# A change to a kernel

A Trainium2 kernel in raw Bass. Each change is traced through the code before it is run; then its result is given, and at the end why.

## The inputs

From the reference program:

~~~python
D_MODEL = 2048
BATCH = 1
SEQ = 256
DEPTH = 1
MIX_WIDTH = D_MODEL
RWKV_HEAD_DIM = 64
RWKV_WIDTH = MIX_WIDTH // 2
RWKV_HEADS = RWKV_WIDTH // RWKV_HEAD_DIM
DECAY_LORA = 64
AAA_LORA = 64
GATE_LORA = 160
DIFF_HEAD_DIM = 64
DIFF_V_DIM = 2 * DIFF_HEAD_DIM
DIFF_WIDTH = MIX_WIDTH // 2
DIFF_HEADS = DIFF_WIDTH // DIFF_V_DIM
DIFF_QK_WIDTH = 2 * DIFF_HEADS * DIFF_HEAD_DIM
Q_BLOCK = 128
ROPE_THETA = 10000.0
D_FF = ((8 * D_MODEL // 3 + 255) // 256) * 256
N_BRANCHES = 2
NORM_EPS = 1e-6
RWKV_GN_EPS = 64e-5
SUBLN_EPS = 1e-5
RWKV_SEG_SIZES = (RWKV_WIDTH, RWKV_WIDTH, RWKV_WIDTH, DECAY_LORA, DECAY_LORA, AAA_LORA, AAA_LORA, GATE_LORA)
RWKV_COLS = sum(RWKV_SEG_SIZES)
DIFF_COLS = 2 * DIFF_QK_WIDTH + DIFF_WIDTH
GATE_COLS = N_BRANCHES * D_MODEL
IN_COLS = RWKV_COLS + DIFF_COLS + GATE_COLS
kernel_name = 'hybrid_rwkv7_diffattn_macaron_encoder'
~~~

The reference program's inputs, by name, type and shape:

~~~text
x: float32 [1, 256, 2048]
ffn1_pre_g: float32 [1, 2048]
ffn1_w_gu: float32 [1, 2048, 11264]
ffn1_w_down: float32 [1, 5632, 2048]
ffn1_post_g: float32 [1, 2048]
mix_pre_g: float32 [1, 2048]
w_in: float32 [1, 2048, 10656]
mu_prev: float32 [1, 3488]
mu_next: float32 [1, 3488]
w0: float32 [1, 2, 1024]
w_up: float32 [1, 2, 64, 1024]
a0: float32 [1, 2, 1024]
a_up: float32 [1, 2, 64, 1024]
g_up: float32 [1, 160, 1024]
k_k: float32 [1, 1024]
k_a: float32 [1, 1024]
r_k: float32 [1, 16, 64]
gn_w: float32 [1, 1024]
gn_b: float32 [1, 1024]
lambda_q1: float32 [1, 64]
lambda_k1: float32 [1, 64]
lambda_q2: float32 [1, 64]
lambda_k2: float32 [1, 64]
subln_g: float32 [1, 128]
w_branch_a: float32 [1, 1024, 2048]
w_branch_b: float32 [1, 1024, 2048]
w_out: float32 [1, 2048, 2048]
mix_post_g: float32 [1, 2048]
ffn2_pre_g: float32 [1, 2048]
ffn2_w_gu: float32 [1, 2048, 11264]
ffn2_w_down: float32 [1, 5632, 2048]
ffn2_post_g: float32 [1, 2048]
~~~

## The kernel

This version passes the check below. Parts that the changes do not touch are left out, as marked.

~~~python
import math
from contextlib import ExitStack
import numpy as np
import concourse.bass as bass
from concourse import mybir
F32 = mybir.dt.float32
F32R = mybir.dt.float32r
ALU = mybir.AluOpType
ACT = mybir.ActivationFunctionType
AX = mybir.AxisListType
P = 128
D = 2048
# ... lines 13 to 16 left out
CW = 512
RING = 4
# ... lines 19 to 22 left out
NH = 16
RW = 1024
LORA = 64
GLORA = 160
RCOLS = 3 * RW + 4 * LORA + GLORA
DCOLS = 3 * 1024
# ... lines 29 to 34 stand in the diff
SUBLN_EPS = 1e-5
LAM_INIT = 0.8 - 0.6 * math.exp(-0.3 * 0)
DECAY = math.exp(-0.5)
QSLOTS = 1 + NM * 3 * NC_ + 2 * NC_
IN_CHUNKS = (3, 2, 3, 3, 2, 3, 2, 3, 3, 2, 3, 2, 3, 3, 2, 3)
IN_ROPE, IN_HEADS = 4, (2, 2, 0)
assert 6 + sum(IN_CHUNKS) == 48
# ... lines 42 to 68 left out
def layer(nc, a, out):
# ... lines 70 to 85 left out
    class Pass:
        def __init__(self, chunks, slots, unroll, width, source, pairs=2):
            self.n0, self.q0, self.stride = Pass.n, Pass.q, 2 // pairs
            self.chunks, self.slots, self.unroll, self.width, self.source = chunks, slots, unroll, width, source
            self.turns = chunks // unroll
            assert chunks % unroll == 0
            Pass.n += chunks * slots
            Pass.q += chunks * self.stride
            assert self.turns == 1 or (unroll * slots % RING == 0 and unroll % 2 == 0)
        def end(self, i, u):
            return self.n0 + (i * self.unroll + u + 1) * self.slots
# ... lines 97 to 109 left out
        ps = []
# ... lines 111 to 119 left out
    p_gate = Pass(8, 8, 2, CW, lambda i, u, j: rows_cols(wi, 0, j, RCOLS + DCOLS + (2 * i + u) * CW, CW))
# ... lines 121 to 124 left out
    passes = [p for g in ffn1 for p in g] + [p_lora, p_rw, p_dif, p_gate, p_ya, p_yb, p_out] + [p for g in ffn2 for p in g]
    def scratch(name, shape):
        return nc.dram_tensor(name, shape, F32).ap()
    h_dram = scratch("h_dram", (T, D))
    dif_dram = scratch("dif_dram", (T, DCOLS))
    gate_dram = scratch("gate_dram", (T, 2 * D))
    v_dram = scratch("v_dram", (NPAIR, P, T))
    g_dram = scratch("g_dram", (NPAIR, P, T))
# ... lines 133 to 138 stand in the diff
            return ctx.enter_context(nc.semaphore(name))
        def sb(scope, name, shape, dt=F32):
            return scope.enter_context(nc.sbuf_tensor(name, shape, dt))
        ps = ctx.enter_context(nc.psum_tensor("ps", [P, 8, 512], F32))
        kc = sb(ctx, "kc", [P, K_END])
# ... lines 144 to 146 left out
        raw = sb(ctx, "raw", [P, RING, SB, CW])
        whi = sb(ctx, "whi", [P, RING, SB, CW], F32R)
        wlo = sb(ctx, "wlo", [P, RING, SB, CW], F32R)
# ... lines 150 to 153 left out
        def room(*names):
            scope = ExitStack()
            tiles = [sb(scope, *n) for n in names]
            return scope, tiles
        def ffn_room(tag):
            return room(("h" + tag, [P, NT, D]), ("f" + tag, [P, NT, D]),
# ... lines 160 to 164 left out
        s_proj, (proj, ybuf, lgd, gupa, gupb, sqb, s16, selt1, _, vst, gst) = room(
# ... lines 166 to 170 left out
        s_q, (q, beta, pend) = room(("q", [P, QSLOTS, C]), ("beta", [P, NM, T]), ("pend", [P, NM, NC_]))
        s_rk, (rr, kr, kkn, wup, aup, lwa) = room(
            ("rr", [P, NPAIR, T]), ("kr", [P, NPAIR, T]), ("kkn", [P, NPAIR, T]),
            ("wup", [P, RW]), ("aup", [P, RW]), ("lwa", [P, 2, T]))
        bst, vb1 = (q[:, QSLOTS - 8 + 4 * i:QSLOTS - 4 + 4 * i, :].rearrange("p c t -> p (c t)") for i in range(2))
        s_e, (dst_a, tz, ie, eie, ld, aa, kd, kds, nst) = room(
            ("dst_a", [P, 2, NT, CW]), ("tz", [P, 2, T]), ("ie", [P, 2, T]), ("eie", [P, 3, T]), ("ld", [P, T]), ("aa", [P, T]), ("kd", [P, T]),
# ... lines 178 to 189 stand in the diff
        s_qkv, (qk, va, mg) = room(("qk", [P, NT, 2 * RW]), ("va", [P, NT, RW]), ("mg", [P, D // CW, NT, CW]))
        ra, rb, pa, pb = (mg[:, i, :, :].rearrange("p t c -> p (t c)") for i in range(4))
        s_n, (selt2, bo, gg, osq, o16) = room(
            ("selt2", [NH, NPAIR * P]), ("bo", [P, NPAIR, T]), ("gg", [P, NPAIR, T]), ("osq", [P, 2, T]), ("o16", [NH, 4, T]))
        s_n.close()
        s_t, (qt_, kt_, lamv, lamb, mx, su, pex, am, amt, ov, oj, os_, gbuf, mt) = room(
# ... lines 196 to 204 left out
        landed = [sem(f"landed{s}") for s in range(RING)]
        hi_ready = sem("hi_ready")
        lo_ready = sem("lo_ready")
        slots_used = sem("slots_used")
        pair_free = [sem("pair_free0"), sem("pair_free1")]
        act_link, dve_link, pool_link = sem("act_link"), sem("dve_link"), sem("pool_link")
        id_in, c_in, g1_in, vr_in, par_in = (sem(n) for n in ("id_in", "c_in", "g1_in", "vr_in", "par_in"))
        x_in = [sem(f"x_in{c}") for c in range(D // CW)]
        vr_zero, vec_t, vec_copied, vec_ready = (sem(n) for n in ("vr_zero", "vec_t", "vec_copied", "vec_ready"))
        ss_ready, ms_ready, rstd_ready = (sem(n) for n in ("ss_ready", "ms_ready", "rstd_ready"))
        fs_ready, fg_ready = sem("fs_ready"), sem("fg_ready")
        ut_done, ut_hi, ut_lo = sem("ut_done"), sem("ut_hi"), sem("ut_lo")
        hm_t, ht_hi, ht_lo = sem("hm_t"), sem("ht_hi"), sem("ht_lo")
        gain_in, h_ready, h_saved, h_back, out_done = (sem(n) for n in ("gain_in", "h_ready", "h_saved", "h_back", "out_done"))
        st_out = [sem("st_out0"), sem("st_out1")]
        sh_t, sh_y, shifted, v_out0, v_out1 = (sem(n) for n in ("sh_t", "sh_y", "shifted", "v_out0", "v_out1"))
        lora_act, gd_ready = sem("lora_act"), sem("gd_ready")
        kk_raw, kk_sq, kk_sum, kk_max, kk_sqrt, kk_rec, kk_bc, kk_ready = (
            sem(n) for n in ("kk_raw", "kk_sq", "kk_sum", "kk_max", "kk_sqrt", "kk_rec", "kk_bc", "kk_ready"))
        g_mm, g_st = sem("g_mm"), sem("g_st")
        g_out = [sem("g_out0"), sem("g_out1")]
        za_mm, za_act, ex_in, ex_out, aa_ready, ra_ready, q_ready = (
            sem(n) for n in ("za_mm", "za_act", "ex_in", "ex_out", "aa_ready", "ra_ready", "q_ready"))
# ... lines 228 to 233 stand in the diff
                             "gh_mm", "gh_ready"))
        s_mm, s_ready, o_mm, o_ready = sem("s_mm"), sem("s_ready"), sem("o_mm"), sem("o_ready")
        gn_sum, gn_mean, gn_bc, gn_cent, gn_sq, gn_var, gn_varv, gn_sqrt, gn_rec, gn_bc2, gn_in, ya_y, ya_hi, ya_lo = (
            sem(n) for n in ("gn_sum", "gn_mean", "gn_bc", "gn_cent", "gn_sq", "gn_var", "gn_varv", "gn_sqrt",
                             "gn_rec", "gn_bc2", "gn_in", "ya_y", "ya_hi", "ya_lo"))
        at_in, lam_sum, lam_exp, roped, qt_mm, qt_ready = (
            sem(n) for n in ("at_in", "lam_sum", "lam_exp", "roped", "qt_mm", "qt_ready"))
        sc_mm, mx_ready, ex_p, am_ready, am_t, amt_ready, pv_mm, pv_sq, pv_ms, pv_rs, yb_ready, yb_t, yb_hi, yb_lo = (
            sem(n) for n in ("sc_mm", "mx_ready", "ex_p", "am_ready", "am_t", "amt_ready", "pv_mm", "pv_sq", "pv_ms",
                             "pv_rs", "yb_ready", "yb_t", "yb_hi", "yb_lo"))
        vr_ready, ik_ready = sem("vr_ready"), sem("ik_ready")
        k_in, k_roped = sem("k_in"), sem("k_roped")
        gt_in = [sem("gt_in0"), sem("gt_in1")]
        mg_ready = sem("mg_ready")
        SS = {e: slice(6 * e, 6 * e + 2) for e in range(6)}
        MS = {e: slice(6 * e + 2, 6 * e + 4) for e in range(6)}
        RS = {e: slice(6 * e + 4, 6 * e + 6) for e in range(6)}
        HALF = slice(40, 48)
        QS = slice(48, 56)
        def slot_of(p, u, j):
            return (p.n0 + u * p.slots + j) % RING
        def walk(eng, p, slot, hooks=(), carried=(), skip=0):
            def turn(i, first):
                for k in range(p.unroll * p.slots):
                    if not (first and k < skip):
                        slot(p.n0 + i * (p.unroll * p.slots) + k, i, k // p.slots, k % p.slots)
                    for at, fn in carried if first else ():
                        if at == k:
                            fn()
                    for at, lag, fn in hooks:
                        if at == k and not (first and lag):
                            fn(i - lag)
            turn(0, True)
            if p.turns > 1:
                with eng.Fori(1, p.turns) as i:
                    turn(i, False)
            return [(at, (lambda fn=fn: fn(p.turns - 1))) for at, lag, fn in hooks if lag]
        LEAD = RING - 1
        def in_steps(p, slot, hooks, then, skip=0):
            for n in range(p.chunks * p.slots):
                i, k = divmod(n, p.unroll * p.slots)
                if n >= skip:
                    slot(p.n0 + n, i, k // p.slots, k % p.slots)
                for at, lag, fn in hooks:
                    if at == k and i >= lag:
                        fn(i - lag)
                yield
            for fn in then:
                fn()
                yield
        W_IN = [(p, i, u) for p in (p_lora, p_rw, p_dif) for i in range(p.turns) for u in range(p.unroll)]
        def chunk_steps(chunks, slot, out, then, skip=0):
            late, n = None, 0
            for p, i, u in chunks:
                for j in range(p.slots):
                    if n >= skip:
                        slot(p)(p.n0 + (i * p.unroll + u) * p.slots + j, i, u, j)
# ... lines 291 to 295 left out
            for k, fn in enumerate(then):
                fn()
# ... lines 298 to 300 left out
        def filler(steps):
            def fill(k):
                for _ in range(k):
                    next(steps, None)
            return fill
        def each_chunk(p, fn):
            if p.unroll == 1:
                return [(3, 1, lambda i: fn(i, 0))]
            return [(3, 1, lambda i: fn(i, 1)), (p.slots + 3, 0, lambda i: fn(i, 0))]
# ... lines 310 to 320 left out
        def _(sp):
            for p in passes:
                def load(n, i, u, j, p=p):
                    s = slot_of(p, u, j)
                    if not (isinstance(n, int) and n < RING):
                        sp.wait_ge(lo_ready, n - RING + 1)
# ... lines 327 to 334 left out
        def rope(engine, x_, t, a_, b_, done, before, queue):
# ... lines 336 to 342 left out
            engine.tensor_tensor(xv[:, :, 1, :], av[:, :, 1, :], bv[:, :, 1, :], ALU.add).then_inc(done, 1)
            queue.wait_ge(done, 2 * before + 2)
        @block.scalar
        def _(act):
            links = [0]
            def link(ins):
                links[0] += 1
                ins.then_inc(act_link, 1)
                act.wait_ge(act_link, links[0])
            def split_hi(p):
                def slot(n, i, u, j):
                    s = slot_of(p, u, j)
                    k = p.n0 + u * p.slots + j
                    act.wait_ge(landed[s], i * (16 * p.unroll * p.slots // RING) + 16 * (k // RING + 1))
                    if not (isinstance(n, int) and n < RING):
                        act.wait_ge(slots_used, n - RING + 1)
                    nc.scalar.activation(whi[:, s, :, 0:p.width], raw[:, s, :, 0:p.width], ACT.Copy).then_inc(hi_ready, 1)
                return slot
# ... lines 361 to 371 left out
            def blocks_hi(e, col, k0, k1):
                for k in range(k0, k1):
                    act.wait_ge(ut_done, ut_base(e) + k + 1)
                    bank = ps[:, 4 + k % 4, 0:T]
                    if col is None:
                        nc.scalar.activation(uhi[:, k, :], bank, ACT.Copy).then_inc(ut_hi, 1)
# ... lines 378 to 386 left out
            def chunk_squares(p, nth, F):
                def fn(i, u):
                    c = 2 * i + u
                    act.wait_ge(pair_free[p.pair(u)], p.uses(i, u) + 1)
                    if not (isinstance(c, int) and 4 * nth + c == 0):
                        act.wait_ge(fs_ready, 4 * nth + c)
                    for t in range(NT):
                        last = nc.scalar.activation(F[4][:, t, :], F[1][:, t, bass.ds(c * CW, CW)], ACT.Square,
                                                    accum_out=sm[:, bass.ds(QS.start + 4 * t + c, 1)])
                    last.then_inc(fs_ready, 1)
                return fn
            def feed_forward(w, F, groups, e, following, beside):
                h, f, hthi, htlo, sg, hm, gain = F
                def group(g, gu, dn, carried):
                    f0, f1 = FF_GROUPS[g]
                    fb = w * FFC + f0
                    def silu(i):
                        if not (isinstance(i, int) and gu.uses(i, 1) == 0):
                            act.wait_ge(pair_free[gu.pair(1)], gu.uses(i, 1))
                        act.wait_ge(slots_used, gu.end(i, 0))
# ... lines 407 to 410 left out
                    def h_hi(i):
                        for b in range(2):
                            act.wait_ge(hm_t, 2 * (fb + i) + b + 1)
                            nc.scalar.activation(hthi[:, bass.ds(4 * i + 2 * b, 2), :],
                                                 ps[:, 4 + b, :].rearrange("p (k t) -> p k t", k=2),
                                                 ACT.Copy).then_inc(ht_hi, 1)
                    carried = walk(act, gu, split_hi(gu), [(9, 1, h_hi), (11, 0, silu)], carried,
                                   skip=RING if g == 0 else 0)
                    carried = walk(act, dn, split_hi(dn), each_chunk(dn, chunk_squares(dn, 2 * w, F)) if g else [], carried)
                    return carried
                carried = beside + pre_norm(2 * w, e, F)
                for g, (gu, dn) in enumerate(groups):
                    carried = group(g, gu, dn, carried)
# ... lines 424 to 436 left out
            nc.scalar.activation(vec[:, R_F1:R_F1 + 16], ps[:, 7, 0:16], ACT.Copy).then_inc(vec_copied, 1)
# ... lines 438 to 443 left out
            def vectors_in_place():
                act.wait_ge(vec_t, 2)
                nc.scalar.activation(vec[:, R_MIX:256], ps[:, 4, R_MIX:256], ACT.Copy).then_inc(vec_copied, 1)
# ... lines 447 to 452 left out
            def to_proj(p):
                def fn(i, u):
                    act.wait_ge(slots_used, p.end(i, u))
                    c0 = (RW_COLS[u] if p is p_rw else 6) * CW
                    for t in range(NT):
                        last = nc.scalar.activation(proj[:, t, c0:c0 + p.width],
                                                    ps[:, 2 * p.pair(u) + t, 0:p.width], ACT.Identity, scale=rstd(2, t))
                    last.then_inc(pair_free[p.pair(u)], 1)
                return fn
            def to_stage(p, tile, func, before):
                def fn(i, u):
                    act.wait_ge(slots_used, p.end(i, u))
                    b = p.pair(u)
                    if not (isinstance(i, int) and i + before == 0):
                        act.wait_ge(st_out[b], 16 * i + 16 * before)
                    for t in range(NT):
                        last = nc.scalar.activation(tile[:, b, t, :], ps[:, 2 * b + t, :], func, scale=rstd(2, t))
                    last.then_inc(pair_free[b], 1)
                return fn
# ... lines 472 to 486 left out
            def shift_block(n):
# ... lines 488 to 491 left out
                nc.scalar.activation(ybuf[0:w, n % 2, 1:T + 1], ps[0:w, 4 + n % 2, 0:T], ACT.Copy)
# ... lines 493 to 504 left out
            def store_g(b):
# ... lines 506 to 508 left out
                nc.scalar.activation(gst[:, b % 2, :], ps[:, 6 + b % 2, 0:T], ACT.Copy).then_inc(g_st, 1)
# ... lines 510 to 533 left out
            def stage_out(m):
                act.wait_ge(n_st, m + 1)
                for h in range(2):
                    act.dma_start(n_out_dst[h, m], nst[C * h:C * (h + 1), m % 2, :, :]).then_inc(n_out[m % 2], 16)
            for m in range(NM):
# ... lines 539 to 549 left out
                    act.wait_ge(ra_ready, 2 * m)
                nc.scalar.activation(eie[:, 0:2, :], ie[:, :, :], ACT.Exp)
                nc.scalar.activation(eie[:, 2, :], ie[:, 0, :], ACT.Exp, scale=-1.0).then_inc(ex_out, 1)
                fill(IN_CHUNKS[m])
                if m >= 2:
                    stage_out(m - 2)
# ... lines 556 to 566 stand in the diff
                act.wait_ge(vt_mm, m + 1)
                if m >= 2:
                    act.wait_ge(o_mm, m - 1)
                nc.scalar.activation(sv[C:P, m % 2, :, :], ps[C:P, 2, :].rearrange("p (c v) -> p c v", c=NC_),
                                     ACT.Copy).then_inc(vt_ready, 1)
            def minus_w(m):
                act.wait_ge(w_mm, m + 1)
                nc.scalar.activation(wt[:, m % 2, :, :], ps[:, 3, :].rearrange("p (c v) -> p c v", c=NC_),
                                     ACT.Copy, scale=-1.0).then_inc(w_ready, 1)
            minus_w(0)
            values(0)
            for m in range(NM):
                if m + 1 < NM:
                    minus_w(m + 1)
                    values(m + 1)
                for c in range(NC_ - 1):
                    act.wait_ge(s_mm, 3 * m + c + 1)
                    nc.scalar.activation(sv[0:C, m % 2, c + 1, :], ps[0:C, 6, 0:2 * C], ACT.Copy).then_inc(s_ready, 1)
# ... lines 585 to 591 left out
            for b in range(NPAIR):
                act.wait_ge(ya_y, b + 1)
                nc.scalar.activation(ythi[:, b, :], oc[:, b, :], ACT.Copy).then_inc(ya_hi, 1)
            first_yb = [lambda k=k: split_hi(p_yb)(p_yb.n0 + k, 0, k // 4, k % 4) for k in range(RING)]
            fill = filler(in_steps(p_ya, split_hi(p_ya), [], first_yb, skip=RING))
# ... lines 597 to 599 left out
            for n in range(16):
                act.wait_ge(qt_mm, n + 1)
                dst = (qt_, kt_)[n // 8][:, n % 8, :]
                nc.scalar.activation(dst, ps[:, 4 + n % 4, 0:T], ACT.Copy).then_inc(qt_ready, 1)
# ... lines 604 to 613 left out
            def maps_out(n):
# ... lines 615 to 618 left out
                nc.scalar.activation(amt[:, v:v + 2, :], ps[:, 4 + n % 2, :].rearrange("p (v t) -> p v t", v=2),
                                     ACT.Copy).then_inc(amt_ready, 1)
# ... lines 621 to 662 left out
            carried = walk(act, p_out, split_hi(p_out), each_chunk(p_out, chunk_squares(p_out, 1, F2)),
# ... lines 664 to 670 left out
        def _(dve):
            links = [0]
            def link(ins):
                links[0] += 1
                ins.then_inc(dve_link, 1)
                dve.wait_ge(dve_link, links[0])
# ... lines 677 to 687 left out
            def pre_norm(nth, e):
                def mean_square():
                    dve.wait_ge(ss_ready, NT * (nth + 1))
                    V.tensor_scalar(sm[:, MS[e]], sm[:, SS[e]], 1.0 / D, EPS, ALU.mult, ALU.add).then_inc(ms_ready, 1)
                return [(9, mean_square), (10, lambda: dve.wait_ge(rstd_ready, e + 1))]
            def times_gain(p, nth, F):
                def fn(i, u):
                    c = 2 * i + u
                    dve.wait_ge(fs_ready, 4 * nth + c + 1)
                    dve.wait_ge(gain_in, 16 * (nth + 1))
                    f = F[1][:, :, bass.ds(c * CW, CW)]
                    V.tensor_tensor(f, f, F[6][:, bass.ds(c * CW, CW)].unsqueeze(1).broadcast_to((P, NT, CW)),
                                    ALU.mult).then_inc(fg_ready, 1)
                return fn
            def gain_hooks(p, nth, F):
                fn = times_gain(p, nth, F)
# ... lines 704 to 723 left out
            def post_norm(e, nth, F, weight):
# ... lines 725 to 727 left out
                V.tensor_scalar(sm[:, MS[e]], sm[:, SS[e]], 1.0 / D / weight ** 2, EPS / weight ** 2,
                                ALU.mult, ALU.add).then_inc(ms_ready, 1)
# ... lines 730 to 732 left out
                def h_chunk(c):
                    for t in range(NT):
                        hc = h[:, t, c * CW:(c + 1) * CW]
                        V.scalar_tensor_tensor(out=hc, in0=f[:, t, c * CW:(c + 1) * CW], scalar=rstd(e, t), in1=hc,
                                               op0=ALU.mult, op1=ALU.add).then_inc(h_ready, 1)
                return h_chunk
            def feed_forward(w, F, groups, e, following, beside):
                h, f, hthi, htlo, sg, hm, gain = F
                def group(g, gu, dn, carried):
                    f0, f1 = FF_GROUPS[g]
                    fb = w * FFC + f0
                    def times_up(i):
                        dve.wait_ge(pair_free[gu.pair(0)], gu.uses(i, 0) + 1)
                        dve.wait_ge(slots_used, gu.end(i, 1))
# ... lines 747 to 757 left out
                    def to_f(i, u):
                        dve.wait_ge(slots_used, dn.end(i, u))
# ... lines 760 to 763 left out
                    carried = walk(dve, gu, split_lo(gu), [(3, 1, times_up), (9, 1, h_lo)], carried,
                                   skip=RING if g == 0 else 0)
                    carried = walk(dve, dn, split_lo(dn), each_chunk(dn, to_f) + (gain_hooks(dn, 2 * w, F) if g else []), carried)
                    return carried
                carried = beside + pre_norm(2 * w, e)
                for g, (gu, dn) in enumerate(groups):
                    carried = group(g, gu, dn, carried)
# ... lines 771 to 809 left out
            def shift_block(n):
# ... lines 811 to 817 left out
                V.scalar_tensor_tensor(out=dst, in0=y[:, 2:T + 2], scalar=vec[0:w, R_MUN + j:R_MUN + j + 1], in1=dst,
                                       op0=ALU.mult, op1=ALU.add).then_inc(shifted, 1)
# ... lines 820 to 822 left out
            for c in range(7):
# ... lines 824 to 826 left out
                for i in range(4 if c < 6 else 0):
                    if c == 0 and i == 1:
                        dve.wait_ge(lora_act, 2)
                        link(V.tensor_scalar(lgd[0:32, 1, :], lgd[0:32, 1, :], 0.5, 0.5, ALU.mult, ALU.add))
                        V.tensor_scalar(lgd[:, 0, :], lgd[:, 0, :], 0.5, 0.5, ALU.mult, ALU.add).then_inc(gd_ready, 1)
# ... lines 832 to 844 left out
            link(V.tensor_copy(q[C:P, 0, :], ident[C:P, C:P]))
            dve.wait_ge(kk_ready, NPAIR)
            def n_evac(m):
                dve.wait_ge(n_mm, m + 1)
                if m >= 2:
                    dve.wait_ge(n_out[m % 2], 32 * (m // 2))
                V.tensor_tensor(nst[:, m % 2, :, :], ps[:, 6 + m % 2, 0:T].rearrange("p (c t) -> p c t", c=NC_),
                                kc[:, K_MN:K_M1].unsqueeze(1).broadcast_to((P, NC_, C)), ALU.mult).then_inc(n_st, 1)
# ... lines 853 to 858 left out
            for m in range(NM):
                b, d = m // 2, m % 2
                sgn = slice(None, None, -1) if d else slice(None)
                r_, k_, kk_ = rr[:, b, sgn], kr[:, b, sgn], kkn[:, b, sgn]
                dve.wait_ge(za_act, m + 1)
                link(V.tensor_scalar(ld[:, :], tz[:, 0, :], -0.5 * DECAY, -0.5 * DECAY, ALU.mult, ALU.add))
                if m:
                    dve.wait_ge(ex_out, m)
                link(V.tensor_tensor_scan(ie[:, 0, :], kc[:, K_RESET:K_COS], ld[:, :], 0.0, ALU.mult, ALU.add))
# ... lines 868 to 870 left out
                link(V.tensor_scalar(kd[:, :], tz[:, 1, :], vecd[:, D_KA + b:D_KA + b + 1], vecd[:, D_KA1 + b:D_KA1 + b + 1],
                                     ALU.mult, ALU.add))
                V.tensor_scalar(aa[:, :], tz[:, 1, :], 0.5, 0.5, ALU.mult, ALU.add).then_inc(aa_ready, 1)
                dve.wait_ge(aa_ready, m + 1)
                link(V.tensor_tensor(kd[:, :], kd[:, :], k_, ALU.mult))
                link(V.tensor_tensor(aa[:, :], aa[:, :], kk_, ALU.mult))
                if d == 0:
                    if b:
                        dve.wait_ge(bon_mm, b)
                    link(V.tensor_copy(kds[:, :], kd[:, :]))
                else:
                    link(V.tensor_tensor(kds[:, :], kds[:, :], kd[:, ::-1], ALU.add))
# ... lines 883 to 890 left out
                V.tensor_copy(pend[:, m, :], ch(eie[:, 0, :])[:, :, C - 1]).then_inc(q_ready, 1)
                if m:
                    n_evac(m - 1)
                if d == 0 and b:
                    bonus(b - 1)
                fill(IN_CHUNKS[m])
# ... lines 897 to 930 stand in the diff
                if m >= 2:
                    dve.wait_ge(gh_mm, 2 * (m - 1))
                at = 1 + 3 * NC_ * NM + NC_ * (m % 2)
                V.tensor_tensor(q[:, at:at + NC_, :], q[:, 0:1, :].broadcast_to((P, NC_, C)),
                                pend[:, m, :].unsqueeze(2).broadcast_to((P, NC_, C)), ALU.mult).then_inc(dd_ready, 1)
            def masked_ab(m):
                for h in range(2):
# ... lines 938 to 940 left out
                    V.tensor_tensor(mb[:, m % 2, 2 * h:2 * h + 2, :],
                                    ps[:, h, :].rearrange("p (c v) -> p c v", c=2),
                                    kc[:, K_M1:K_MG].unsqueeze(1).broadcast_to((P, 2, 4 * C)), ALU.mult).then_inc(ab_ready, 1)
            def masked_gh(m):
                for h in range(2):
# ... lines 946 to 948 left out
                    V.tensor_tensor(gh[:, m % 2, 4 * h:4 * h + 4, :],
                                    ps[:, 4 + h, :].rearrange("p (c v) -> p c v", c=4),
                                    kc[:, K_MG:K_RESET].unsqueeze(1).broadcast_to((P, 4, 2 * C)), ALU.mult).then_inc(gh_ready, 1)
            def to_oc(m):
# ... lines 953 to 955 left out
                if m % 2:
                    V.tensor_tensor(oc[:, b, :], oc[:, b, :], src[:, ::-1], ALU.add).then_inc(o_ready, 1)
# ... lines 958 to 965 left out
            for m in range(NM):
                if m + 2 < NM:
# ... lines 968 to 971 left out
                if m + 1 < NM:
# ... lines 973 to 979 left out
            V.tensor_scalar(o16[:, 1, :], ps[0:NH, 1, 0:T], 1.0 / 64, GN_EPS, ALU.mult, ALU.add).then_inc(gn_varv, 1)
# ... lines 981 to 983 left out
            for b in range(NPAIR):
                dve.wait_ge(gn_bc2, b + 1)
                y = oc[:, b, :]
                link(V.scalar_tensor_tensor(out=y, in0=y, scalar=vec[:, R_GNW + b:R_GNW + b + 1],
                                            in1=ps[:, 4 + b % 4, 0:T], op0=ALU.mult, op1=ALU.mult))
                link(V.scalar_tensor_tensor(out=y, in0=y, scalar=vec[:, R_GNB + b:R_GNB + b + 1], in1=bo[:, b, :],
                                            op0=ALU.add, op1=ALU.add))
# ... lines 991 to 994 left out
            def merge_a(c):
                b = p_ya.pair(0)
                dve.wait_ge(slots_used, p_ya.end(c // 2, c % 2))
# ... lines 998 to 1002 left out
            def merge_b(c):
                b = p_yb.pair(c % 2)
                dve.wait_ge(slots_used, p_yb.end(c // 2, c % 2))
# ... lines 1006 to 1012 left out
                V.tensor_tensor(mg[:, c, :, :], mg[:, c, :, :], mt[:, :, :], ALU.add).then_inc(mg_ready, 1)
# ... lines 1014 to 1051 left out
            def norm_heads(g):
# ... lines 1053 to 1055 left out
                V.tensor_tensor(ov[:, :, :], ps[:, 6, :].rearrange("p (v i) -> p v i", v=4),
                                os_[:, 8:12].unsqueeze(2).broadcast_to((P, 4, P)), ALU.mult).then_inc(yb_ready, 1)
            def head_squares(g):
                dve.wait_ge(pv_sq, g + 1)
                V.tensor_scalar(os_[:, 4:8], os_[:, 0:4], 1.0 / P, SUBLN_EPS, ALU.mult, ALU.add).then_inc(pv_ms, 1)
# ... lines 1061 to 1103 left out
            def out_to_f(i, u):
                dve.wait_ge(slots_used, p_out.end(i, u))
# ... lines 1106 to 1108 left out
            carried = walk(dve, p_out, split_lo(p_out), each_chunk(p_out, out_to_f) + gain_hooks(p_out, 1, F2),
# ... lines 1110 to 1119 left out
        def _(pe):
            mm = nc.tensor.matmul
            def product(p, hi, lo, ready=None):
                def slot(n, i, u, j):
                    s = slot_of(p, u, j)
                    first = isinstance(i, int) and i == 0 and u == 0
# ... lines 1126 to 1139 left out
                    last.then_inc(slots_used, 1)
                return slot
            def from_u(p, e):
                return product(p, lambda u, k: uhi[:, k, :], lambda u, k: ulo[:, k, :],
                               (lambda j: pe.wait_ge(ut_lo, ut_base(e) + SB * (j + 1))) if e is not None else None)
# ... lines 1145 to 1163 left out
            def feed_forward(w, F, groups, e, beside):
                h, f, hthi, htlo, sg, hm, gain = F
                def group(g, gu, dn, carried):
# ... lines 1167 to 1183 left out
                    carried = walk(pe, gu, from_u(gu, e if g == 0 else None), [(3, 1, turn_h)], carried)
                    carried = walk(pe, dn, product(dn, lambda u, k: hthi[:, k, :], lambda u, k: htlo[:, k, :], h_ready_),
                                   [], carried)
                    return carried
                carried = beside
                for g, (gu, dn) in enumerate(groups):
                    carried = group(g, gu, dn, carried)
# ... lines 1191 to 1220 left out
            def kk_sums(b):
                pe.wait_ge(kk_sq, b + 1)
                mm(ps[0:NH, 6, 0:T], kc[:, K_SEL + NH * b:K_SEL + NH * (b + 1)], sqb[:, b % 4, :],
                   start=(b == 0), stop=(b == NPAIR - 1)).then_inc(kk_sum, 1)
            def kk_spread(b):
                if b >= 2:
                    pe.wait_ge(kk_ready, b - 1)
                mm(ps[:, 6 + b % 2, 0:T], selt1[:, b * P:(b + 1) * P], s16[:, 0, :], start=True, stop=True).then_inc(kk_bc, 1)
            def g_product(b):
# ... lines 1230 to 1232 left out
                mm(o, gupa[:, b * P:(b + 1) * P], lgd[:, 0, :], start=True, stop=False)
                mm(o, gupb[:, b * P:(b + 1) * P], lgd[0:32, 1, :], start=False, stop=True).then_inc(g_mm, 1)
# ... lines 1235 to 1258 left out
            def low_rank(m):
# ... lines 1260 to 1262 left out
                rows = slice(LORA * d, LORA * (d + 1))
                sgn = slice(None, None, -1) if d else slice(None)
                mm(ps[:, 4 + m % 2, 0:T], wup[rows, b * P:(b + 1) * P], lwa[rows, 0, sgn], start=True, stop=True)
                mm(ps[:, 4 + m % 2, T:2 * T], aup[rows, b * P:(b + 1) * P], lwa[rows, 1, sgn],
                   start=True, stop=True).then_inc(za_mm, 1)
            def n_products(m):
                pe.wait_ge(q_ready, m + 1)
                pe.wait_ge(ra_ready, 2 * m + 2)
                if m >= 2:
                    pe.wait_ge(n_st, m - 1)
# ... lines 1273 to 1276 left out
                for c in range(NC_):
                    for h in range(2):
                        r = slice(C * h, C * (h + 1))
                        last = mm(ps[r, 6 + m % 2, c * C:(c + 1) * C], beta[r, m, c * C:(c + 1) * C],
                                  q[r, 1 + 3 * (NC_ * m + c) + 2, :], start=True, stop=True)
                last.then_inc(n_mm, 1)
# ... lines 1283 to 1287 left out
            for m in range(NM):
                fill(IN_CHUNKS[m])
                n_products(m)
                if m % 2:
                    b = m // 2
                    pe.wait_ge(bon_in, b + 1)
                    pe.wait_ge(n_st, m)
# ... lines 1295 to 1302 stand in the diff
                if c == 0:
                    pe.wait_ge(dd_ready, m + 1)
                    if m:
                        pe.wait_ge(ab_ready, 2 * m)
                at = 1 + 3 * (NC_ * m + c)
                dd = 1 + 3 * NC_ * NM + NC_ * (m % 2) + c
                for h in range(2):
                    r = slice(C * h, C * (h + 1))
                    o = ps[r, c // 2, (c % 2) * 4 * C:(c % 2 + 1) * 4 * C]
                    mm(o[:, 0:2 * C], beta[r, m, c * C:(c + 1) * C], q[r, at:dd + 1:dd - at, :], start=True, stop=True)
                    last = mm(o[:, 2 * C:4 * C], q[r, at + 2, :], q[r, 0:at + 2:at + 1, :], start=True, stop=True)
                if c % 2:
                    last.then_inc(ab_mm, 1)
            def values_t(m):
# ... lines 1317 to 1324 left out
                for c in range(NC_):
                    last = mm(ps[C:P, 2, c * P:(c + 1) * P], vt[:, c * C:(c + 1) * C], ident, start=True, stop=True)
                last.then_inc(vt_mm, 1)
            def w_products(m):
# ... lines 1329 to 1331 left out
                for c in range(NC_):
                    for h in range(2):
                        r = slice(C * h, C * (h + 1))
                        last = mm(ps[r, 3, c * P:(c + 1) * P], zs[r, NC_ * m + c, :], mb[r, m % 2, c, 2 * C:4 * C],
                                  start=True, stop=True)
                last.then_inc(w_mm, 1)
            def gh_products(m):
# ... lines 1339 to 1342 left out
                for c in range(NC_):
                    at = 1 + 3 * (NC_ * m + c)
                    dd = 1 + 3 * NC_ * NM + NC_ * (m % 2) + c
                    for h in range(2):
                        r = slice(C * h, C * (h + 1))
                        o = ps[:, 4 + h, c * P:(c + 1) * P]
                        mm(o, wt[r, m % 2, c, :], mb[r, m % 2, c, 0:2 * C], start=True, stop=False)
                        last = mm(o, ik[r, c, :], q[r, at:dd + 1:dd - at, :], start=False, stop=True)
                        if c == NC_ - 1:
                            last.then_inc(gh_mm, 1)
            def recur(m, c):
# ... lines 1354 to 1361 left out
                if c < NC_ - 1:
                    for h in range(2):
                        last = mm(ps[0:C, 6, h * C:(h + 1) * C], gh[:, m % 2, NC_ * h + c, C:2 * C],
                                  sv[:, m % 2, c, h * C:(h + 1) * C], start=True, stop=True)
                    last.then_inc(s_mm, 1)
                for h in range(2):
                    last = mm(ps[C * h:C * (h + 1), 7, c * C:(c + 1) * C], sv[:, m % 2, c, h * C:(h + 1) * C],
                              gh[:, m % 2, NC_ * h + c, 0:C], start=True, stop=True)
# ... lines 1370 to 1378 left out
            for m in range(NM):
                if m + 1 < NM:
# ... lines 1381 to 1388 left out
            pe.wait_ge(ab_ready, 2 * NM)
            pe.wait_ge(o_ready, NM)
# ... lines 1391 to 1396 left out
            for b in range(NPAIR):
                if b >= 4:
                    pe.wait_ge(gn_cent, b - 3)
                mm(ps[:, 4 + b % 4, 0:T], selt2[:, b * P:(b + 1) * P], o16[:, 0, :], start=True, stop=True).then_inc(gn_bc, 1)
# ... lines 1401 to 1405 left out
            for b in range(NPAIR):
                if b >= 4:
                    pe.wait_ge(ya_y, b - 3)
                mm(ps[:, 4 + b % 4, 0:T], selt2[:, b * P:(b + 1) * P], o16[:, 3, :], start=True, stop=True).then_inc(gn_bc2, 1)
# ... lines 1410 to 1490 left out
        def _(pool):
            links = [0]
            G = nc.gpsimd
            def link(ins):
                links[0] += 1
                ins.then_inc(pool_link, 1)
                pool.wait_ge(pool_link, links[0])
# ... lines 1498 to 1502 left out
            link(G.memset(sm[:, HALF], -0.5))
# ... lines 1504 to 1523 left out
            def stores():
                for n in range(p_dif.chunks * p_dif.slots):
                    if n and n % p_dif.slots == 0:
                        store_chunk(n // p_dif.slots - 1)
                    yield
            fill = filler(stores())
# ... lines 1530 to 1545 left out
            for m in range(NM):
# ... lines 1547 to 1551 left out
                sgn = slice(None, None, -1) if d else slice(None)
# ... lines 1553 to 1559 left out
                    pool.wait_ge(bon_st, b)
                    pool.dma_start(bonus_dram[b - 1], bst[:, :]).then_inc(bon_out, 16)
                fill(IN_CHUNKS[m])
            store_chunk(p_dif.chunks - 1)
            pool.wait_ge(bon_st, NPAIR)
            pool.dma_start(bonus_dram[NPAIR - 1], bst[:, :]).then_inc(bon_out, 16)
# ... lines 1566 to 1572 stand in the diff
                    b = p_gate.pair(c % 2)
# ... lines 1574 to 1589 stand in the diff
                at = 1 + 3 * NC_ * m
                G.tensor_copy(ik[:, :, C:2 * C], q[:, at:at + 3 * NC_, :].rearrange("p (c w) t -> p c w t", w=3)[:, :, 1, :]).then_inc(ik_ready, 1)
            link(G.tensor_copy(ik[:, :, 0:C], q[:, 0:1, :].broadcast_to((P, NC_, C))))
            kappas(0)
            for b in range(NPAIR):
                if b:
# ... lines 1596 to 1605 left out
            kappas(NM - 1)
            pool.wait_ge(gh_mm, 2 * NM)
# ... lines 1608 to 1620 left out
            def load_gate(w, c):
                if w and c >= 2:
                    pool.wait_ge(mg_ready, c - 1)
                elif w or c >= 2:
# ... lines 1625 to 1639 left out
            pool.wait_ge(slots_used, p_yb.end(1, 1))
# ... lines 1641 to 1665 left out
~~~

## The check

Each version is built for the chip and then run in the instruction-level simulator with its race detector on. The run must end, and the outputs must be finite and agree with the reference within bounds. A version can fail by a data race, a semaphore race, a deadlock, NaN or inf, wrong values, a read of memory that it has not written, or a refusal by the build. The simulator fills memory that was never written with NaN and refuses most reads of bytes that still belong to an earlier tile. The race detector takes semaphore waits and drains, with what follows from them, as order. Queue order serves between TensorE's matmuls and transposes, except in the row-tile case below; on another engine it does not order a compute instruction's write after an earlier compute instruction's read, whatever the distance. It also counts as data races, when nothing orders them, two engines on one PSUM bank and 32-partition quadrant, reads included; two matmuls from different row tiles of one tiling mode into one bank and quadrant; and two Pool instructions in which different Q7 cores both read or both write the same 16 partitions, the cores being counted from each operand's start partition. A wait on an engine's compute instruction covers its earlier compute instructions. Most reads of SBUF or PSUM bytes last written under another tensor's name are refused, padding included.

## Change 1, to the kernel above

~~~diff
--- before.py
+++ after.py
@@ -29,6 +29,7 @@
 NBLK = -(-RCOLS // P)
 C = 64
 NC_ = T // C
+HC = C // 2
 NM = 2 * NPAIR
 EPS = 1e-6
 GN_EPS = 64e-5
@@ -133,6 +134,7 @@
     bonus_dram = scratch("bonus_dram", (NPAIR, P, T))
     n_dram = scratch("n_dram", (2, NM, NC_, C, C))
     z_dram = scratch("z_dram", (2, NM, NC_, C, C))
+    z1t_dram = scratch("z1t_dram", (2, NM, NC_, HC, HC))
     ctx = ExitStack()
     with ctx:
         def sem(name):
@@ -178,12 +180,14 @@
             ("kds", [P, T]), ("nst", [P, 2, NC_, C]))
         s_e.close()
         s_rk.close()
-        s_z, (z, zt, _, gst_g) = room(("z", [P, C, C]), ("zt", [P, 32 * 32]), ("z_gap", [P, 24 * 256]),
+        s_z, (z, zt, _, gst_g) = room(("z", [P, C + 1, C]), ("zt", [P, HC * HC]), ("z_gap", [P, 24 * 256]),
                                       ("gst_g", [P, 2, NT, CW]))
         s_z.close()
         s_r, (zs, vb, vrev, mb, wt, gh, sv, ik, oc) = room(
             ("zs", [P, NM * NC_, C]), ("vb", [P, T]), ("vrev", [P, T]), ("mb", [P, 2, NC_, 4 * C]),
             ("wt", [P, 2, NC_, 2 * C]), ("gh", [P, 2, 2 * NC_, 2 * C]), ("sv", [P, 2, NC_, 2 * C]), ("ik", [P, NC_, 2 * C]), ("oc", [P, NPAIR, T]))
+        z1t = mb[:, :, :, :].rearrange("p a c (e t) -> p (a c e) t", t=HC)
+        vz = gh[:, :, :, :].rearrange("p a c (e t) -> p (a c e) t", t=HC)
         s_r.close()
         s_q.close()
         s_y, (ythi, ytlo) = room(("ythi", [P, 16, T], F32R), ("ytlo", [P, 16, T], F32R))
@@ -228,6 +232,12 @@
         bon_in, bon_mm, bon_st, bon_out, v1_in = (sem(n) for n in ("bon_in", "bon_mm", "bon_st", "bon_out", "v1_in"))
         n_mm, n_st, z_in, z_done, z_out, zs_in = (sem(n) for n in ("n_mm", "n_st", "z_in", "z_done", "z_out", "zs_in"))
         n_out = [sem("n_out0"), sem("n_out1")]
+        z1t_out, z1t_in, vz_mm, vz_ready, z12_mm, z12_ready = (
+            sem(n) for n in ("z1t_out", "z1t_in", "vz_mm", "vz_ready", "z12_mm", "z12_ready"))
+        ZG = 4
+        PER_ZG = NM * NC_ // ZG
+        GATE_SLOTS = p_gate.chunks * p_gate.slots
+        Z_FIRST, Z_LAST, ZS_AT, VZ_AT, Z12_AT, ZG_STEP = 8, 30, 36, 42, 44, 3
         vb_in = sem("vb_in")
         sv_zero, dd_ready, vt_mm, vt_ready, ab_mm, ab_ready, w_mm, w_ready, gh_mm, gh_ready = (
             sem(n) for n in ("sv_zero", "dd_ready", "vt_mm", "vt_ready", "ab_mm", "ab_ready", "w_mm", "w_ready",
@@ -556,11 +566,32 @@
             stage_out(NM - 2)
             stage_out(NM - 1)
             fill(1)
-            carried = walk(act, p_gate, split_hi(p_gate), each_chunk(p_gate, to_stage(p_gate, gst_g, ACT.Sigmoid, 3)), (), skip=RING)
-            for _, fn in carried:
-                fn()
+            def vz_out(g):
+                act.wait_ge(vz_mm, g + 1)
+                for h in range(2):
+                    r = slice(C * h + HC, C * (h + 1))
+                    last = nc.scalar.activation(vz[r, PER_ZG * g:PER_ZG * (g + 1), :],
+                                                ps[r, 4 + g % 2, :].rearrange("p (j t) -> p j t", t=HC), ACT.Copy)
+                last.then_inc(vz_ready, 1)
+            def z12_out(g):
+                act.wait_ge(z12_mm, g + 1)
+                for h in range(2):
+                    r = slice(C * h, C * h + HC)
+                    last = nc.scalar.activation(zs[r, PER_ZG * g:PER_ZG * (g + 1), HC:C],
+                                                ps[r, 6 + g % 2, :].rearrange("p (j t) -> p j t", t=HC), ACT.Copy)
+                last.then_inc(z12_ready, 1)
+            gate_out = to_stage(p_gate, gst_g, ACT.Sigmoid, 3)
+            fill = filler(in_steps(p_gate, split_hi(p_gate), each_chunk(p_gate, gate_out), [], skip=RING))
+            for k in range(GATE_SLOTS):
+                fill(1)
+                for g in range(ZG):
+                    if k == VZ_AT + ZG_STEP * g + RING:
+                        vz_out(g)
+                    if k == Z12_AT + ZG_STEP * g + RING:
+                        z12_out(g)
+            gate_out(p_gate.turns - 1, 1)
             ahead(p_ya)
-            act.wait_ge(zs_in, 32)
+            act.wait_ge(zs_in, 32 * ZG)
             for b in range(2):
                 act.wait_ge(st_out[b], 16 * 7)
             def values(m):
@@ -897,34 +928,35 @@
             n_evac(NM - 1)
             bonus(NPAIR - 1)
             fill(1)
-            ones = z[:, :, :].rearrange("p c t -> p (c t)")[:, 0:C * C:C + 1]
-            def steps_before(k):
-                first, last = 8, slots - 9
-                return min(max(k - first, 0) * (C - 1) // (last - first), C - 1)
+            ones = z[:, 0:C, :].rearrange("p c t -> p (c t)")[:, 0:C * C:C + 1]
+            zd = z[:, :, :].rearrange("p c t -> p (c t)").rearrange("p (k x) -> p k x", k=2)[:, :, 0:HC * C].rearrange(
+                "p k (c t) -> p k c t", t=C)[:, :, :, 0:HC]
+            STEP_WORK = [120 + 2 * s * (HC - 1 - s) for s in range(HC)]
+            def steps_by(k):
+                share = min(max(k - Z_FIRST, 0) / (Z_LAST - Z_FIRST), 1)
+                return next(i for i in range(HC + 1) if sum(STEP_WORK[:i]) >= share * sum(STEP_WORK) - 1)
             def step(s):
+                n = HC - 1 - s
                 if s == 0:
                     dve.wait_ge(z_in, 16)
                     link(V.memset(ones, 1.0))
-                    return
-                if s >= C - 1:
-                    return
-                n = C - 1 - s
-                prod = zt[:, 0:s * n].rearrange("p (c t) -> p c t", c=s)
-                rest = z[:, 0:s, s + 1:C]
-                link(V.tensor_tensor(prod, z[:, 0:s, s:s + 1].broadcast_to((P, s, n)),
-                                     z[:, s:s + 1, s + 1:C].broadcast_to((P, s, n)), ALU.mult))
-                if s == C - 2:
-                    V.tensor_tensor(rest, rest, prod, ALU.add).then_inc(z_done, 1)
+                elif n:
+                    prod = zt[:, 0:2 * s * n].rearrange("p (k c t) -> p k c t", k=2, c=s)
+                    rest = zd[:, :, 0:s, s + 1:HC]
+                    link(V.tensor_tensor(prod, zd[:, :, 0:s, s:s + 1].broadcast_to((P, 2, s, n)),
+                                         zd[:, :, s:s + 1, s + 1:HC].broadcast_to((P, 2, s, n)), ALU.mult))
+                    link(V.tensor_tensor(rest, rest, prod, ALU.add))
                 else:
-                    link(V.tensor_tensor(rest, rest, prod, ALU.add))
+                    V.tensor_copy(zt[:, :].rearrange("p (t c) -> p t c", c=HC),
+                                  z[:, 0:HC, 0:HC].rearrange("p c t -> p t c")).then_inc(z_done, 1)
             slots = p_gate.chunks * p_gate.slots
             for k in range(slots):
                 if k >= RING:
                     split_lo(p_gate)(p_gate.n0 + k, 0, k // p_gate.slots, k % p_gate.slots)
-                for s in range(steps_before(k), steps_before(k + 1)):
+                for s in range(steps_by(k), steps_by(k + 1)):
                     step(s)
             ahead(p_ya)
-            dve.wait_ge(zs_in, 32)
+            dve.wait_ge(zs_in, 32 * ZG)
             V.memset(sv[0:C, 0, 0, :], 0.0)
             V.memset(sv[0:C, 1, 0, :], 0.0).then_inc(sv_zero, 1)
             def ends(m):
@@ -1295,8 +1327,36 @@
                     mm(ps[:, 6, T:2 * T], headsum[:, :], kds[:, :], start=True, stop=True).then_inc(bon_mm, 1)
                 if m + 2 < NM:
                     low_rank(m + 2)
-            walk(pe, p_gate, from_u(p_gate, None))
-            pe.wait_ge(zs_in, 32)
+            def vz_products(g):
+                if g == 0:
+                    pe.wait_ge(n_st, NM)
+                    pe.wait_ge(z1t_in, 32)
+                pe.wait_ge(zs_in, 32 * (g + 1))
+                if g >= 2:
+                    pe.wait_ge(vz_ready, g - 1)
+                for j in range(PER_ZG):
+                    for h in range(2):
+                        a_, b_, mc = slice(C * h, C * h + HC), slice(C * h + HC, C * (h + 1)), PER_ZG * g + j
+                        last = mm(ps[b_, 4 + g % 2, j * HC:(j + 1) * HC], zs[a_, mc, HC:C], z1t[a_, mc, :], start=True, stop=True)
+                last.then_inc(vz_mm, 1)
+            def z12_products(g):
+                pe.wait_ge(vz_ready, g + 1)
+                if g >= 2:
+                    pe.wait_ge(z12_ready, g - 1)
+                for j in range(PER_ZG):
+                    for h in range(2):
+                        a_, b_, mc = slice(C * h, C * h + HC), slice(C * h + HC, C * (h + 1)), PER_ZG * g + j
+                        last = mm(ps[a_, 6 + g % 2, j * HC:(j + 1) * HC], vz[b_, mc, :], zs[b_, mc, HC:C], start=True, stop=True)
+                last.then_inc(z12_mm, 1)
+            fill = filler(in_steps(p_gate, from_u(p_gate, None), [], []))
+            for k in range(GATE_SLOTS):
+                fill(1)
+                for g in range(ZG):
+                    if k == VZ_AT + ZG_STEP * g:
+                        vz_products(g)
+                    if k == Z12_AT + ZG_STEP * g:
+                        z12_products(g)
+            pe.wait_ge(z12_ready, ZG)
             for b in range(2):
                 pe.wait_ge(pair_free[b], (p_gate.q0 + 8 - b + 1) // 2)
             def alpha_beta(m, c):
@@ -1566,7 +1626,7 @@
             pool.wait_ge(n_out[0], 32 * (NM // 2))
             pool.wait_ge(n_out[1], 32 * (NM // 2))
             pool.wait_ge(bon_out, 16 * NPAIR)
-            pool.dma_start(z[:, :, :].rearrange("p c t -> p (c t)"),
+            pool.dma_start(z[:, 0:C, :].rearrange("p c t -> p (c t)"),
                            n_dram.rearrange("h m c s t -> (h m c) (s t)")).then_inc(z_in, 16)
             def store_gates(chunks):
                 for c in chunks:
@@ -1574,16 +1634,26 @@
                     pool.wait_ge(pair_free[b], p_gate.uses(c // 2, c % 2) + 1)
                     pool.dma_start(gate_dram[:, c * CW:(c + 1) * CW].rearrange("(t p) n -> p t n", p=P),
                                    gst_g[:, b, :, :]).then_inc(st_out[b], 16)
-            store_gates(range(6))
+            store_gates(range(3))
             pool.wait_ge(z_done, 1)
             pool.dma_start(z_dram.rearrange("h m c s t -> (h m c) (s t)"),
-                           z[:, :, :].rearrange("p c t -> p (c t)")).then_inc(z_out, 16)
+                           z[:, 0:C, :].rearrange("p c t -> p (c t)")).then_inc(z_out, 16)
+            pool.dma_start(z1t_dram.rearrange("h m c s t -> (h m c) (s t)"), zt[:, :]).then_inc(z1t_out, 16)
+            store_gates([3])
+            pool.wait_ge(z1t_out, 16)
+            for h in range(2):
+                pool.dma_start(z1t[C * h:C * h + HC, :, :], z1t_dram[h].rearrange("m c s t -> s (m c) t")).then_inc(z1t_in, 16)
             pool.wait_ge(z_out, 16)
-            for h in range(2):
-                pool.dma_start(zs[C * h:C * (h + 1), :, :],
-                               z_dram[h].rearrange("m c s t -> s (m c) t")).then_inc(zs_in, 16)
-            store_gates(range(6, 8))
-            pool.wait_ge(zs_in, 32)
+            for g in range(ZG):
+                pool.wait_ge(slots_used, p_gate.n0 + ZS_AT + ZG_STEP * g)
+                ms = slice(NM // ZG * g, NM // ZG * (g + 1))
+                for h in range(2):
+                    pool.dma_start(zs[C * h:C * (h + 1), PER_ZG * g:PER_ZG * (g + 1), :],
+                                   z_dram[h, ms].rearrange("m c s t -> s (m c) t")).then_inc(zs_in, 16)
+                if g == 1:
+                    store_gates([4])
+            store_gates(range(5, 8))
+            pool.wait_ge(zs_in, 32 * ZG)
             def kappas(m):
                 if m:
                     pool.wait_ge(gh_mm, 2 * m)
~~~

### Trace

1. Hunks in order.
 - `HC = 32`, plus a new `z1t_dram` of (2,16,4,32,32).
 - `z1t` is a view of `mb`, `vz` a view of `gh`.
 - Six semaphores are added, with `ZG = 4`, `PER_ZG = 16`, `GATE_SLOTS = 64`.
 - ACT: `vz_out` (PSUM 4/5) and `z12_out` (PSUM 6/7) go among the gate slots.
 - DVE: elimination runs on the two 32x32 diagonal blocks, then a transposing copy goes into `zt`.
 - PE: `vz_products` and `z12_products`.
 - Pool: a narrower `z` load, a `z1t_dram` round trip, and `zs` loaded in four groups, all on `zs_in`.

2. Views. A row of `z` is 65*64 = 4160 elements, and its halves are 2080 each. Offset 2080 is row 32, column 32, so `zd[:,1,c,t]` is z[32+c, 32+t]; its last element is 2080+31*64+31 = 4095. The view stays inside the loaded 4096 elements. The 64 entries of `ones` end at 4095. `mb` gives 2*4*8 = 64 blocks of 32 and `gh` gives 2*8*4 = 64. All shapes fit, and the uses keep the underlying tensor names.

3. Addresses, relative to the room start. `z` takes 0..16640, `zt` 16640..20736, `z_gap` to 45312, and `gst_g` 45312..53504. In the old `s_e` room `kds` starts at 53248, so `gst_g` now covers 256 bytes of `kds`. Could ACT overwrite it while PE reads it? Those bytes belong to the odd half, taken here as first written by `gate_out(0, 1)` after `slots_used` reaches that chunk's end. The bonus matmul stands earlier on PE, so this wait covers it. In the later room `gst_g` overlaps `oc`, and ACT's `st_out` waits for 112 remain. Room size is no issue, since `s_rk` plus `s_e` reached about 56320.

4. DVE schedule. `steps_by(8)` is 0. At k = 30 the share is 1, and the tolerance of 1 is below the last work item of 120, so the result is 32. Steps 0..31 each run once, by k = 29. Step 1 has n = 30 and prod size 60; step 15 has 2*15*16 = 480 of 1024; step 30 has n = 1; step 31 has n = 0 and takes the copy. The products and sums are linked, so the copy sees finished values and `zt` has no pending reader. The patterns have three free dimensions, matching the three 3-D patterns that the Trainium skill on DVE operands names for tensor_tensor. `z_done` covers the earlier DVE work.

5. Algebra. `zt` holds Z1[c,t] at (t,c). PE forms vz[j,c] = sum_t N12[t,j] Z1[c,t], the transpose of Z1 N12. The second product is sum_j vz[j,c] Z2[j,k] = Z1 N12 Z2, the off-diagonal block of the inverse. `z12_out` writes rows 0..31 and columns 32..63 of each head half. The values are right if the operands have landed.

6. PE placement. Each group fills 16*32 = 512 columns, one bank. Row tiles 0 and 64 write quadrants 1 and 3; row tiles 32 and 96 write quadrants 0 and 2. No quadrant of a bank takes two row tiles within a group. Could the DVE bonus read of bank 6 still run? `z1t_in` follows `z_done`, which follows that bonus on DVE, and `z12_products` comes after it. Reuse of a bank waits on `vz_ready` or `z12_ready`. Closed.

7. Old bytes under `mb` and `gh`. The `mb` load follows `z1t_out`, hence the read of `zt`. `n_st` and `z_done` stand after the uses of `wup` and `kkn`. `vz` overlaps `dst_a`; ACT's gate outputs with `before` 3 have already waited for 48 on both `st_out`, the six dif stores. Closed.

8. Cycle check. ACT slot 46 needs 43 gate slots used, which PE has before `vz_products(0)`; ACT then runs `vz_out(0)`. PE after slot 44 needs that `vz_ready`. ACT's k = 48 needs 45 slots, which are available. `store_gates([4])` waits for the gate output at ACT slot 43, which needs only 40 or 41 slots. The last hook is k = 57, below 64. No deadlock appears.

9. `zs_in` counts. Pool runs, for each g, `pool.wait_ge(slots_used, p_gate.n0 + ZS_AT + ZG_STEP * g)` and then two DMAs with `.then_inc(zs_in, 16)`. Thresholds are 36, 39, 42, 45. PE runs `pe.wait_ge(zs_in, 32 * (g + 1))` after slots 42, 45, 48, 51. Can group 1 be in flight while PE waits for 32? At PE's wait 43 slots have been issued, so the thresholds 39 and 42 can both be met; groups 0, 1 and 2 (six DMAs) may be outstanding. Group 3 needs 45 and so cannot be issued before PE passes the first wait.

10. Does any line hold group 1 until group 0 has landed? Between the groups Pool waits only on `slots_used`, plus `pair_free` inside `store_gates([4])` after g = 1. Neither depends on `zs_in` for group 0, because PE's first such wait comes after slot 42. The Trainium skill on DMA states that each DMA's 16 increments come from engines finishing independently, and that two DMAs in flight on one semaphore can let a later one's increments fill an earlier wait. Common issue from Pool gives no completion order. The value 32 can thus be reached from parts of groups 0, 1 and 2.

11. Middle and last groups. For the wait at 64, group 2 is likewise issued with no tie to group 1, and group 3 can be issued from 45 slots, before PE's wait after slot 45. The wait at 128 is the full total and is sound. `z1t_in` at 32 is also its full total. Only the intermediate values of `zs_in` are ambiguous. Its consequence would be `zs` read by matmul before group 0 landed.

12. Weighing. Addresses, algebra, banks and progress close. The fault is the shared `zs_in` with partial waits at 32, 64 and 96, which other groups' increments can meet; it is structural and first met at `vz_products(0)`. The unordered `zs` read is its consequence. A semaphore race is the forecast.

Verdict before the run: it fails with a semaphore race (chance of passing: 8 in 100).

### Result

The version failed with a semaphore race.

~~~text
SemaphoreRace: PE (I-12439) waits for semaphore $179 zs_in >= 32, which can be met by Pool (I-17721) (incremented it to 16), Pool (I-17722) (incremented it to 32) and also by Pool (I-17724) (incremented it to 48), Pool (I-17725) (incremented it to 64): on hardware the wait may pass after either.
~~~

## Trying a fix

Steps 9 to 12 found it: PE's wait for 32 on `zs_in` counts I-17721 and I-17722, while I-17724 and I-17725 belong to group 1. A repair must order each group after the previous landing; a Pool wait covers 32, 64 and 96 without new semaphores.

~~~diff
--- before.py
+++ after.py
@@ -1647,4 +1647,6 @@
             for g in range(ZG):
                 pool.wait_ge(slots_used, p_gate.n0 + ZS_AT + ZG_STEP * g)
+                if g:
+                    pool.wait_ge(zs_in, 32 * g)
                 ms = slice(NM // ZG * g, NM // ZG * (g + 1))
                 for h in range(2):
~~~

Before group g is issued, only 32 * g increments exist, so Pool's wait is a full total. Later increments are then ordered after those that PE's wait counted. The new wait rests only on DMAs already issued, so it adds no cycle with PE or ACT, and `store_gates([4])` still precedes group 2. A fault in the new views or banks could still be hidden; the recounted address ranges show none, so passing is likely. Chance of passing: 87 in 100.

The patched version passed the check.

The pass confirms that landing order between the groups clears the message; the patched version was not run on a chip. The patch cures the fault but adds more order than needed. Pool now stands at each earlier landing, so the loads of different groups no longer overlap, and its later stores, `store_gates([4])` included, stand behind those waits. One semaphore per group in place of `zs_in` would keep that overlap: PE would wait for 32 on the group's own semaphore, and the waits of ACT, DVE and Pool for `32 * ZG` would each become a wait for 32 on all four. So the try's sentence that a repair must order each group after the previous landing is too strong.

## Why change 1 failed

The deciding rule is on the Trainium skill's DMA page: a DMA's 16 increments come from engines that finish independently, so two DMAs in flight on one semaphore can fill each other's counts. Before the change `zs_in` had two DMAs and every wait asked for 32, the full total. By the same page a chip could be harmed too: PE could multiply stale `zs` bytes (not run).

The trace in hindsight. Steps 9 and 10 decided it, and both hold: thresholds 36 and 39 against a PE wait after slot 42, and no wait by Pool on group 0. The message names group 1 as the rival; group 2, which step 9 adds, follows from the code but is not named. In step 3, "first written by `gate_out(0, 1)`" rests on the left-out `pair`, by which `gate_out(0, 0)` is the one that first writes the odd half; the `slots_used` wait closes the overlap for either half. Step 1 calls the `z` load narrower, but `z[:, 0:C, :]` still takes 4096 elements per partition, as before; only the tile grew. The patched version passed with the same views, banks and elimination, which settles those doubts for the check.

To carry over. For each wait below a semaphore's final total, look at the increments that the wait does not count. Where DMAs raise the semaphore, each must be ordered after the wait, or after the increments that the wait counts; one that is ordered after neither can fill the count early. Splitting one bulk DMA load into groups on its old semaphore makes such waits.
